# A change to a kernel

A Trainium2 kernel in Tile. Each change is traced through the code before it is run; then its result is given, and at the end why.

## The reference

~~~python
import math
import jax, jax.numpy as jnp
from jax import lax
import numpy as np
D_MODEL = 1024
BATCH = 1
SEQ = 512
DEPTH = 1
PLE_DIM = 256
HEAD_DIM = 64
A_Q_HEADS = 8
A_KV_HEADS = 2
A_GROUP = A_Q_HEADS // A_KV_HEADS
A_WINDOW = 128
B_HEADS = 8
B_PATTERNS = ((128, 1), (512, 4), (2048, 16))
N_HEADS_TOTAL = A_Q_HEADS + B_HEADS
A_Q = A_Q_HEADS * HEAD_DIM
A_KV = A_KV_HEADS * HEAD_DIM
B_W = B_HEADS * HEAD_DIM
D_IN = A_Q + 2 * A_KV + 3 * B_W
D_MIX = A_Q + B_W
D_FF = 2816
NUM_BUCKETS = 32
MAX_DISTANCE = 2048
BLOCK = 128
EPS = 1e-6
NEG_INF = -1e30
kernel_name = "hymba_swa_sink_dilated_macaron_layer"
def rms_norm(x, g):
    xf = x.astype(jnp.float32)
    y = xf * lax.rsqrt(jnp.mean(xf * xf, axis=-1, keepdims=True) + EPS)
    return (y * g.astype(jnp.float32)).astype(x.dtype)
def swiglu(x, w_gu, w_down):
    g, u = jnp.split(x @ w_gu, 2, axis=-1)
    return (jax.nn.silu(g) * u) @ w_down
def t5_bucket(dist):
    max_exact = NUM_BUCKETS // 2
    n = jnp.maximum(dist, 0)
    nf = jnp.maximum(n, 1).astype(jnp.float32)
    large = max_exact + (jnp.log(nf / max_exact) / math.log(MAX_DISTANCE / max_exact)
                         * (NUM_BUCKETS - max_exact)).astype(jnp.int32)
    large = jnp.minimum(large, NUM_BUCKETS - 1)
    return jnp.where(n < max_exact, n, large)
def banded_attention(q, k, v, rel_bias, max_dist, stride):
    n, L, hkv, grp, dh = q.shape
    bq = math.gcd(L, BLOCK)
    nb = L // bq
    nk = bq + max_dist
    pad = ((0, 0), (max_dist, 0), (0, 0), (0, 0))
    k_pad = jnp.pad(k, pad)
    v_pad = jnp.pad(v, pad)
    key_idx = jnp.arange(nb)[:, None] * bq + jnp.arange(nk)[None, :]
    kb = k_pad[:, key_idx]
    vb = v_pad[:, key_idx]
    qb = q.reshape(n, nb, bq, hkv, grp, dh)
    logits = jnp.einsum('nbqhgd,nbkhd->nbhgqk', qb, kb,
                        preferred_element_type=jnp.float32) * (dh ** -0.5)
    rel = jnp.arange(bq)[:, None] + max_dist - jnp.arange(nk)[None, :]
    bias = rel_bias[t5_bucket(rel * stride)].astype(jnp.float32)
    bias = bias.reshape(bq, nk, hkv, grp).transpose(2, 3, 0, 1)
    in_band = (rel >= 0) & (rel <= max_dist)
    key_pos = key_idx - max_dist
    valid = in_band[None] & (key_pos >= 0)[:, None, :]
    logits = jnp.where(valid[None, :, None, None], logits + bias, NEG_INF)
    m = jnp.max(logits, axis=-1)
    pr = jnp.exp(logits - m[..., None])
    s = jnp.sum(pr, axis=-1)
    o = jnp.einsum('nbhgqk,nbkhd->nbqhgd', pr, vb.astype(jnp.float32))
    o = o.reshape(n, L, hkv, grp, dh)
    m = m.transpose(0, 1, 4, 2, 3).reshape(n, L, hkv, grp)
    s = s.transpose(0, 1, 4, 2, 3).reshape(n, L, hkv, grp)
    return o, m, s
def to_classes(t, r):
    b, s = t.shape[:2]
    rest = t.shape[2:]
    t = jnp.moveaxis(t.reshape((b, s // r, r) + rest), 2, 1)
    return t.reshape((b * r, s // r) + rest)
def from_classes(t, b, r):
    n, L = t.shape[:2]
    rest = t.shape[2:]
    t = jnp.moveaxis(t.reshape((b, r, L) + rest), 1, 2)
    return t.reshape((b, L * r) + rest)
def sink_swa_gqa(q_a, k_a, v_a, sinks, rel_bias_a):
    b, s, _ = q_a.shape
    q = q_a.reshape(b, s, A_KV_HEADS, A_GROUP, HEAD_DIM)
    k = k_a.reshape(b, s, A_KV_HEADS, HEAD_DIM)
    v = v_a.reshape(b, s, A_KV_HEADS, HEAD_DIM)
    o, m, den = banded_attention(q, k, v, rel_bias_a, A_WINDOW - 1, 1)
    sink = sinks.reshape(A_KV_HEADS, A_GROUP).astype(jnp.float32)
    m_all = jnp.maximum(m, sink)
    scale = jnp.exp(m - m_all)
    total = den * scale + jnp.exp(sink - m_all)
    o = o * (scale / total)[..., None]
    return o.reshape(b, s, A_Q)
def dilated_mixture(q_b, k_b, v_b, rel_bias_b):
    b, s, _ = q_b.shape
    q = q_b.reshape(b, s, B_HEADS, 1, HEAD_DIM)
    k = k_b.reshape(b, s, B_HEADS, HEAD_DIM)
    v = v_b.reshape(b, s, B_HEADS, HEAD_DIM)
    outs, maxes, dens = [], [], []
    for window, dil in B_PATTERNS:
        o, m, den = banded_attention(to_classes(q, dil), to_classes(k, dil), to_classes(v, dil),
                                     rel_bias_b, window // dil, dil)
        outs.append(from_classes(o, b, dil))
        maxes.append(from_classes(m, b, dil))
        dens.append(from_classes(den, b, dil))
    m_stack = jnp.stack(maxes)
    m_all = jnp.max(m_stack, axis=0)
    w = jnp.exp(m_stack - m_all)
    num = jnp.sum(w[..., None] * jnp.stack(outs), axis=0)
    den_all = jnp.sum(w * jnp.stack(dens), axis=0)
    return (num / den_all[..., None]).reshape(b, s, B_W)
def setup_inputs(seed: int = 0) -> dict:
    key = jax.random.key(seed)
    ks = jax.random.split(key, 24)
    f32 = jnp.float32
    def w(k, shape, fan_in):
        return jax.random.normal(k, shape, f32) * (fan_in ** -0.5)
    def gain(k, shape):
        return 1.0 + 0.05 * jax.random.normal(k, shape, f32)
    def small(k, shape, scale=0.02):
        return scale * jax.random.normal(k, shape, f32)
    D = D_MODEL
    return {
        "x": jax.random.normal(ks[0], (BATCH, SEQ, D), f32),
        "p": jax.random.normal(ks[1], (DEPTH, BATCH, SEQ, PLE_DIM), f32),
        "rel_bias": small(ks[2], (NUM_BUCKETS, N_HEADS_TOTAL), 0.5),
        "ffn1_pre_g": gain(ks[3], (DEPTH, D)),
        "ffn1_w_gu": w(ks[4], (DEPTH, D, 2 * D_FF), D),
        "ffn1_w_down": w(ks[5], (DEPTH, D_FF, D), D_FF),
        "ffn1_post_g": gain(ks[6], (DEPTH, D)),
        "attn_pre_g": gain(ks[7], (DEPTH, D)),
        "w_in": w(ks[8], (DEPTH, D, D_IN), D),
        "b_in": small(ks[9], (DEPTH, D_IN)),
        "sinks": small(ks[10], (DEPTH, A_Q_HEADS), 0.5),
        "w_out": w(ks[11], (DEPTH, D_MIX, D), D_MIX),
        "b_out": small(ks[12], (DEPTH, D)),
        "attn_post_g": gain(ks[13], (DEPTH, D)),
        "ffn2_pre_g": gain(ks[14], (DEPTH, D)),
        "ffn2_w_gu": w(ks[15], (DEPTH, D, 2 * D_FF), D),
        "ffn2_w_down": w(ks[16], (DEPTH, D_FF, D), D_FF),
        "ffn2_post_g": gain(ks[17], (DEPTH, D)),
        "ple_pre_g": gain(ks[18], (DEPTH, D)),
        "w_ple_gate": w(ks[19], (DEPTH, D, D), D),
        "w_ple_proj": w(ks[20], (DEPTH, PLE_DIM, D), PLE_DIM),
        "ple_post_g": gain(ks[21], (DEPTH, D)),
    }
def reference(x, p, rel_bias, ffn1_pre_g, ffn1_w_gu, ffn1_w_down, ffn1_post_g,
              attn_pre_g, w_in, b_in, sinks, w_out, b_out, attn_post_g,
              ffn2_pre_g, ffn2_w_gu, ffn2_w_down, ffn2_post_g,
              ple_pre_g, w_ple_gate, w_ple_proj, ple_post_g):
    h = x
    splits = [A_Q, A_Q + A_KV, A_Q + 2 * A_KV, A_Q + 2 * A_KV + B_W, A_Q + 2 * A_KV + 2 * B_W]
    for i in range(DEPTH):
        f = swiglu(rms_norm(h, ffn1_pre_g[i]), ffn1_w_gu[i], ffn1_w_down[i])
        h = h + 0.5 * rms_norm(f, ffn1_post_g[i])
        z = rms_norm(h, attn_pre_g[i]) @ w_in[i] + b_in[i]
        q_a, k_a, v_a, q_b, k_b, v_b = jnp.split(z, splits, axis=-1)
        out_a = sink_swa_gqa(q_a, k_a, v_a, sinks[i], rel_bias[:, :A_Q_HEADS])
        out_b = dilated_mixture(q_b, k_b, v_b, rel_bias[:, A_Q_HEADS:])
        mix = jnp.concatenate([out_a, out_b], axis=-1).astype(x.dtype)
        att = mix @ w_out[i] + b_out[i]
        h = h + rms_norm(att, attn_post_g[i])
        f = swiglu(rms_norm(h, ffn2_pre_g[i]), ffn2_w_gu[i], ffn2_w_down[i])
        h = h + 0.5 * rms_norm(f, ffn2_post_g[i])
        gate = jax.nn.sigmoid(rms_norm(h, ple_pre_g[i]) @ w_ple_gate[i])
        e = p[i] @ w_ple_proj[i]
        h = h + rms_norm(gate * e, ple_post_g[i])
    return h
_drawn_inputs = setup_inputs
def setup_inputs(seed=0):
    import zlib
    import numpy as np
    out = dict(_drawn_inputs(seed))
    spreads = {}
    factors = {'sinks': 8.0,
     'ffn2_pre_g': 2.912,
     'ffn2_post_g': 4.168,
     'ple_pre_g': 19.184,
     'ple_post_g': 3.035}
    for name, (base, spread) in spreads.items():
        noise = np.random.default_rng([zlib.crc32(name.encode()), seed]).standard_normal(out[name].shape)
        drawn = base * np.exp(spread * noise) if base else spread * noise
        out[name] = __import__('jax').numpy.asarray(drawn.astype(out[name].dtype))
    for name, factor in factors.items():
        out[name] = (out[name] * factor).astype(out[name].dtype)
    return out
~~~

## The kernel

This version passes the check below. Parts that the changes do not touch are left out, as marked.

~~~python
import math
from contextlib import ExitStack
import numpy as np
import concourse.bass as bass
import concourse.tile as tile
from concourse import mybir
from concourse.masks import make_identity
from concourse._compat import with_exitstack
F32 = mybir.dt.float32
F32R = mybir.dt.float32r
AF = mybir.ActivationFunctionType
ALU = mybir.AluOpType
S, D, FF, DIN = 512, 1024, 2816, 2304
P, NT, NK, NFF = 128, 4, 8, 22
EPS = 1e-6
MASKED = -8e30
QA, KA, VA, QB, KB = 0, 4, 5, 6, 10
VB_COL = 1792
NPAIR, LAST = 11, 3
SUMS_AT = [3 + 3 * m // 2 for m in range(NPAIR)]
def _buckets(n):
    d = np.arange(n)
    nf = np.maximum(d, 1).astype(np.float32)
    large = 16 + (np.log(nf / np.float32(16)) / np.float32(math.log(2048 / 16)) * np.float32(16)).astype(np.int32)
    return np.where(d < 16, d, np.minimum(large, 31))
def bias_constants():
    b = _buckets(512)
    out = []
    for n in (640, 384):
        pick = np.zeros((32, n), np.float32)
        add = np.full((8, n), MASKED, np.float32)
        for r in range(n):
            d = r - 127 if r < n - 1 else -1
            if n == 640:
                c = int(0 <= d <= 128) + int(d >= 0 and d % 4 == 0) + int(d >= 0 and d % 16 == 0)
            else:
                c = int(0 <= d <= 127)
# ... lines 38 to 43 left out
def hybrid_layer(ctx: ExitStack, tc: tile.TileContext, x, p, rel_bias, ffn1_pre_g, ffn1_w_gu, ffn1_w_down,
# ... lines 45 to 48 left out
    pool = ctx.enter_context(tc.tile_pool(name="sb", bufs=1))
    hpool = ctx.enter_context(tc.tile_pool(name="hp", bufs=1))
    psp = ctx.enter_context(tc.tile_pool(name="ps", bufs=1, space=bass.MemoryType.PSUM))
    ctx.enter_context(tc.manual_schedule(engines={mybir.EngineType.PE}))
    def sb(shape, dt, name):
        return pool.tile(shape, dt, name=name, tag=name)
    def dram(ap, offset, dims):
        return bass.AP(tensor=ap.tensor, offset=offset, ap=dims)
    PS = psp.tile([P, 8, 512], F32, name="banks", tag="banks")
    XH = sb([P, NK, 512], F32R, "xh")
    XL = sb([P, NK, 512], F32R, "xl")
    H1 = sb([P, NFF, 512], F32R, "hb")
    WR = sb([P, 8, 1024], F32R, "wr")
    RAW = sb([P, 4, 1024], F32, "raw")
    FB = sb([P, 6656], F32, "fb")
    BC = sb([P, 3, 1024], F32, "bc")
# ... lines 65 to 76 left out
    def mm(o, l, r, start, stop, loose=False):
        nc.tensor.matmul(o, l, r, start=start, stop=stop, skip_group_check=loose)
    def f32(a):
        return a.bitcast(F32)
    cur = {}
    def lower(dt, name):
        cur["t"] = hpool.tile([P, NFF, 512], dt, name=name, tag="lower")
    def flat(a):
        return a.rearrange("p a b -> p (a b)")
    def ht(u):
        return flat(cur["t"][:, 2 * u:2 * u + 2, :]), flat(H1[:, 2 * u:2 * u + 2, :])
    ring = [(WR[:, 2 * i, :], WR[:, 2 * i + 1, :]) for i in range(4)]
    h1 = flat(H1)
    def half_slot(h, j):
        return h[:, j * 2048:j * 2048 + 1024], h[:, j * 2048 + 1024:j * 2048 + 2048]
    W = {}
    state = {"raw": 0, "h": {}, "lo": nc.vector}
    def source(key):
        kind, i = key[0], key[1]
        if kind in ("g1", "u1", "g2", "u2"):
            w = ffn1_w_gu if kind[1] == "1" else ffn2_w_gu
            off = (FF if kind[0] == "u" else 0) + i * P
            return dram(w, off, [[2 * FF, P], [P * 2 * FF, NK], [1, P]])
        if kind == "z":
            return dram(w_in, i * P, [[DIN, P], [P * DIN, NK], [1, P]])
        if kind == "vb":
            return dram(w_in, 2 * i * P * DIN + VB_COL, [[DIN, P], [P * DIN, 2], [1, 512]])
        w = {"o": w_out, "gate": w_ple_gate, "ple": w_ple_proj}[kind]
        return dram(w, i * P * D, [[D, P], [1, D]])
    def halves(v, first, step, n=2, w=512):
        a = v[:, first:first + 1]
        return bass.AP(tensor=a.tensor, offset=a.offset, ap=[a.ap[0], [step, n], [1, w]])
    def two(v):
        return v.rearrange("p (a b) -> p a b", a=2)
    def cut(src, hi, lo):
        nc.scalar.copy(hi, src)
        nc.vector.tensor_tensor(lo, src, f32(hi), op=ALU.subtract)
# ... lines 114 to 144 left out
    def prep(key, slot):
        if key[0][0] in "abAceB" and len(key[0]) == 2 and key[0] != "vb":
            return operand(key, slot)
        hi, lo = slot
        raw = RAW[:, state["raw"] % 4, :]
        state["raw"] += 1
        src = source(key)
        dst = raw
        if key[0] in ("g1", "u1", "g2", "u2", "z"):
            dst = raw.rearrange("p (k c) -> p k c", k=NK)
        elif key[0] == "vb":
            dst = raw.rearrange("p (k c) -> p k c", k=2)
        nc.sync.dma_start(dst, src)
        nc.scalar.copy(hi, raw)
        state["lo"].tensor_tensor(lo, raw, f32(hi), op=ALU.subtract)
        W[key] = slot
# ... lines 161 to 164 left out
    def in_x(slot):
        return any(slot is a for a in xslots)
    def pick(key):
        down = key[0][0] in "abcAeB" and key[0][1] in "12"
        second = down and key[0][0] in "acB"
        mine = free if down and not (second and key[1] >= NPAIR - LAST) else [a for a in free if not in_x(a)]
        if key[0] == "ple":
            mine = [a for a in free if in_x(a)]
        if second and NPAIR - LAST - 2 <= key[1] < NPAIR - LAST:
            mine = sorted(mine, key=lambda a: not in_x(a))
        if not mine:
# ... lines 176 to 179 left out
    def pump():
        while todo and free:
            slot = pick(todo[0])
            if slot is None:
                break
            prep(todo.pop(0), slot)
    def release(key):
        slot = W.pop(key)
        if any(slot is r for r in retired):
            gone(slot)
        else:
            free.append(slot)
        pump()
    gone_slots, after = [], []
    def gone(slot):
        gone_slots.append(slot)
        for need, more in list(after):
            if all(any(x is g for g in gone_slots) for x in need):
                after.remove((need, more))
                free.append(more)
    def retire(slot):
        retired.append(slot)
        if any(slot is f for f in free):
            free[:] = [f for f in free if f is not slot]
            gone(slot)
    def kview(slot, k):
        return slot[0][:, k * P:(k + 1) * P], slot[1][:, k * P:(k + 1) * P]
    def wstat(o, slot, k, cols, start, stop):
        wh, wl = kview(slot, k)
        mm(o, wh, XH[:, k, cols], start, False)
        mm(o, wh, XL[:, k, cols], False, False)
        mm(o, wl, XH[:, k, cols], False, stop)
    def xstat(outs, ah, al, wh, wl, start, stop):
        n = len(outs)
        for i in range(n):
            mm(outs[i], ah, wh[:, i * 512:(i + 1) * 512], start, False)
        for i in range(n):
            mm(outs[i], ah, wl[:, i * 512:(i + 1) * 512], False, False)
        for i in range(n):
            mm(outs[i], al, wh[:, i * 512:(i + 1) * 512], False, stop)
    def slot2(i):
        return PS[:, 2 * i:2 * i + 2, :]
    cnt = {"h": 0, "x": 0, "s": 0}
    def buf(kind):
        i = cnt[kind]
        cnt[kind] += 1
        base = {"x": 0, "h": 3}[kind] + i % 3
        return FB[:, base * 1024:(base + 1) * 1024]
    def col():
        i = cnt["s"] % 32
        cnt["s"] += 1
        return small[:, i:i + 1]
    def rstd(src, junk, half):
        ms, r = col(), col()
        nc.scalar.activation(junk, src, AF.Square, scale=1.0 / (16.0 if half else 32.0), accum_out=ms)
        nc.gpsimd.tensor_scalar(ms, ms, 4 * EPS if half else EPS, None, op0=ALU.add)
        nc.gpsimd.tensor_tensor(r, ms, neghalf, op=ALU.pow)
        return r
    def load_h(t, src=None, h=None):
        if h is None:
            h = buf("h")
        nc.sync.dma_start(h, (hd if src is None else src)[t * P:(t + 1) * P, :])
        return h
    def pre(t, h, gain, xs):
        with tc.high_priority():
            r = rstd(h, xs, False)
            nc.vector.scalar_tensor_tensor(xs, h, r, gain, op0=ALU.mult, op1=ALU.mult)
        return xs
    def post(t, f, gain, half, y, junk):
        h = state["h"].pop(t, None)
        if h is None:
            h = load_h(t, x if state.get("first") else None)
        with tc.high_priority():
            r = rstd(f, junk, half)
            nc.vector.tensor_tensor(y, f, gain, op=ALU.mult)
            nc.vector.scalar_tensor_tensor(h, y, r, h, op0=ALU.mult, op1=ALU.add)
        return h
    def store_h(t, h):
        nc.sync.dma_start(hd[t * P:(t + 1) * P, :], h)
    def transpose_x(t, xs, slot):
        ps = slot2(slot)
        for k in range(NK):
            nc.tensor.transpose(ps[:, k // 4, (k % 4) * P:(k % 4 + 1) * P], xs[:, k * P:(k + 1) * P], ident)
        cols = slice(t * P, (t + 1) * P)
        with tc.high_priority():
            for i in range(2):
                v = ps[:, i, :].rearrange("p (k c) -> p k c", k=4)
                xh, xl = XH[:, 4 * i:4 * i + 4, cols], XL[:, 4 * i:4 * i + 4, cols]
                nc.scalar.copy(xh, v)
                nc.vector.tensor_tensor(xl, v, f32(xh), op=ALU.subtract)
    def bcast(i, vec, n=1024, off=0):
        nc.sync.dma_start(BC[:, i, :n], dram(vec, off, [[0, P], [1, n]]))
        return BC[:, i, :n]
    def gu_half(ffn, ff, slot, cols, mid=None):
        ps = slot2(slot)
        for i, kind in enumerate("gu"):
            w = W[(kind + ffn, ff)]
            for k in range(NK):
                wstat(ps[:, i, cols], w, k, cols, k == 0, k == NK - 1)
            if i == 0 and cols.stop == 512:
                release(("g" + ffn, ff))
            if i == 0 and mid:
                mid()
    def gu_evac(ffn, ff, slot):
        ps = slot2(slot)
        v = flat(cur["t"])[:, (ff // 2) * 1024:(ff // 2 + 1) * 1024]
        h = two(v[:, 256:768]) if ff % 2 else halves(v, 0, 768, w=256)
        nc.scalar.activation(h, two(ps[:, 0, :]), AF.Silu)
        nc.vector.tensor_tensor(h, h, two(ps[:, 1, :]), op=ALU.mult)
        if ff % 2:
            nc.vector.tensor_tensor(v[:, 256:512], v[:, 256:512], v[:, 0:256], op=ALU.add)
            ends = halves(v, 0, 768, w=256)
            nc.vector.tensor_tensor(ends, ends, halves(v, 512, 0, w=256), op=ALU.add)
        return v[:, 256:257] if ff % 2 else v[:, 0:1]
    sums = {(n, m): tc.dram_tile([P, 2560], F32, name=f"sums{n}_{m}") for n in "12" for m in range(NPAIR)}
    def pair_raw(m):
        return FB[:, (m % 2) * 2048:(m % 2 + 1) * 2048]
    def touch(a, done):
        nc.vector.tensor_scalar(a, done, 1.0, None, op0=ALU.mult)
    def pair_load(n, m):
        w = ffn1_w_down if n == "1" else ffn2_w_down
        nc.gpsimd.dma_start(two(pair_raw(m)), dram(w, 2 * m * P * D, [[D, P], [P * D, 2], [1, D]]))
    def pair_sums(n, m):
        raw, o = pair_raw(m), FB[:, 4096:6656]
        b11, b12, b21, b22 = (raw[:, i * 512:(i + 1) * 512] for i in range(4))
        for i, (x1, x2, op) in enumerate(((b11, b22, ALU.add), (b21, b11, ALU.subtract), (b12, b22, ALU.subtract),
                                          (b11, b12, ALU.add), (b21, b22, ALU.add))):
            nc.vector.tensor_tensor(o[:, i * 512:(i + 1) * 512], x1, x2, op=op)
        nc.gpsimd.dma_start(sums[(n, m)][:, :], o)
    def gu_slot(ff):
        return {0: 0, 1: 2, 2: 3}.get(ff, (ff + 2) % 4)
    halfA, halfB, full = slice(0, 256), slice(256, 512), slice(0, 512)
    HEAD_FF = 3
    def gu_list(ffn):
        return [(kind + ffn, ff) for ff in range(NFF) for kind in "gu"]
    def down_list(n):
        keys = []
        for m in range(NPAIR):
            keys += ([("e" + n, m // 2)] if m % 2 == 0 else []) + [("b" + n, m), ("A" + n, m)]
        for m in range(NPAIR):
            keys += [("a" + n, m), ("c" + n, m), ("B" + n, m)]
        keys += [("ple", 0), ("ple", 1)]
        return keys
# ... lines 323 to 325 left out
    def load_p(n):
        nc.sync.dma_start(praw, dram(p, "12".index(n) * 256 * 256, [[256, P], [P * 256, 2], [1, 256]]))
    def transpose_p(n, bank):
        for k in range(2):
            for t in range(2):
                c = (2 * k + t) * P
                nc.tensor.transpose(bank[:, c:c + P], praw[:, t, k * P:(k + 1) * P], ident)
        nc.scalar.copy(eslot[n][:, 0:512], bank)
        nc.vector.tensor_tensor(eslot[n][:, 512:1024], bank, f32(eslot[n][:, 0:512]), op=ALU.subtract)
    def e_tile(n, t):
        ps = slot2(t)
        for k in range(2):
            c = (2 * k + t) * P
            w = W[("ple", k)]
            for j, (a, b) in enumerate(((0, w[0]), (0, w[1]), (512, w[0]))):
                for i in range(2):
                    mm(ps[:, i, :], eslot[n][:, a + c:a + c + P], b[:, i * 512:(i + 1) * 512], k + j == 0, k + j == 3)
# ... lines 343 to 350 left out
    def in_order():
        return tc.manual_schedule(engines={mybir.EngineType.Activation, mybir.EngineType.DVE})
    def warm(n):
        for _ in range(n):
            nc.tensor.transpose(PS[:, 0, 0:P], ident, ident)
# ... lines 356 to 397 left out
    def product(bank, i, x, xc, y, yc, start, stop):
        (xh, xl), (yh, yl) = x, y
        xs, ys = slice(xc + i * P, xc + (i + 1) * P), slice(yc, yc + 512)
        mm(bank[i], xh[:, xs], yh[:, ys], start, False, True)
        mm(bank[i], xh[:, xs], yl[:, ys], False, False, True)
        mm(bank[i], xl[:, xs], yh[:, ys], False, stop, True)
# ... lines 404 to 434 left out
        def m2(m, i, e=False):
            product(C21, i, W[("B" + n, m)], 768, W[("a" + n, m)], 0, False, e)
        def m3(m, i, e=False):
            product(C12, i, W[("B" + n, m)], 512, W[("c" + n, m)], 0, False, e)
        def m6(m, i, e=False):
            product(C22, i, W[("B" + n, m)], 0, W[("c" + n, m)], 512, False, e)
        def m7(m, i, e=False):
            product(C11, i, W[("B" + n, m)], 256, W[("a" + n, m)], 512, False, e)
        def done(m):
            for k in "acB":
                release((k + n, m))
# ... lines 446 to 484 left out
    def tables_load():
        nc.sync.dma_start(rb, rel_bias)
        for n, pick, add, h0, dst, base in tabs:
            nc.sync.dma_start(BC[0:32, 0, base:base + n], pick)
            nc.sync.dma_start(BC[0:8, 2, base:base + n], add)
        nc.sync.dma_start(br, b_in.rearrange("(f c) -> f c", c=P))
        nc.sync.dma_start(psink, dram(sinks, 0, [[0, P], [1, 8]]))
        nc.vector.tensor_scalar(nsink, psink, -1.0, None, op0=ALU.mult)
# ... lines 493 to 508 left out
    def tr_first(t):
        if t >= 2:
            transpose_x(t, xss.pop(t), 1)
        if t == 3:
            tables_load()
# ... lines 514 to 517 left out
    def first_extra():
        for a in slots1:
            retire(a)
        assert not todo
        lower(F32R, "heads")
        for j in range(4):
            prep(("vb", j), half_slot(flat(cur["t"]), 1 + j))
        state["lo"] = nc.gpsimd
        todo.extend([("z", f) for f in (QB, KB, QB + 1, KB + 1, QB + 2, KB + 2, QB + 3, KB + 3, KA, VA, 0, 1, 2, 3)])
        todo.extend([("o", f) for f in (6, 7, 0, 1)])
    xss = {}
    def finish1(t):
        y = buf("x")
        h = post(t, flat(slot2(t)), g_post, True, y, y)
        store_h(t, h)
        xss[t] = pre(t, h, g_pre, y)
    def between_parts(t):
        transpose_x(t - 2, xss.pop(t - 2), t - 2)
# ... lines 536 to 538 left out
    def first(fn):
        def run(*a):
            with tc.high_priority():
                return fn(*a)
        return run
    def sooner(fn):
        def run(*a):
            with tc.high_priority(offset=400):
                return fn(*a)
        return run
# ... lines 549 to 551 left out
    def vtile(t):
        return (H0, H1)[t % 2][:, 2 * (t // 2):2 * (t // 2) + 2, :].rearrange("p a (h s c) -> p (a h) s c", s=2, c=64)
# ... lines 554 to 580 left out
    MH, ML = H0[:, 6:14, :], H1[:, 6:14, :]
    VAT = H0[:, 4:6, :].rearrange("p a (b g s c) -> p (a b) g s c", b=2, g=2, s=2)
# ... lines 583 to 586 left out
    def heads(a):
        return a.rearrange("p (h c) -> p h c", h=2)
    def tab(s):
        if s >= 4:
            return FB[:, 5888:6400] if s % 2 == 0 else FB[:, 1792:2304]
        return FB[:, 5632:6656] if s % 2 == 0 else FB[:, 4608:5632]
    def pa(s, j):
        base = (s % 2) * 4096 + j * 896
        return FB[:, base:base + 896]
    def load_tab(s):
        if s < 4:
            nc.sync.dma_start(tab(s).rearrange("p (h c) -> p h c", h=2),
                              dram(tbb, 2 * s * 640, [[1, P], [640, 2], [1, 512]]))
        else:
            nc.sync.dma_start(tab(s).rearrange("p (h c) -> p h c", h=2),
                              dram(tba, 2 * (s - 4) * 384, [[1, P], [384, 2], [1, 256]]))
    def z_mm(f, bank, k0, k1):
        for k in range(k0, k1):
            wstat(PS[:, bank, :], W[("z", f)], k, full, k == 0, k == NK - 1)
        if k1 == NK:
            release(("z", f))
    OWN = [slice(0, 64), slice(64, 128)]
    @sooner
    def q_evac(s, f, bank):
        q = heads(qslot[s % 2])
        for j in range(2):
            nc.scalar.activation(q[OWN[j], j, :], PS[OWN[j], bank, :], AF.Identity, bias=bfeat[OWN[j], f:f + 1])
        for j in range(2):
            nc.vector.scalar_tensor_tensor(q[OWN[1 - j], j, :], PS[OWN[j], bank, :], bfeat[OWN[j], f:f + 1],
                                           f32(q[OWN[j], j, :]), op0=ALU.add, op1=ALU.subtract)
    @sooner
    def k_evac(slot, f, bank):
        kh, kl = heads(slot[0]), heads(slot[1])
        for j in range(2):
            nc.scalar.activation(kh[OWN[j], j, :], PS[OWN[j], bank, :], AF.Identity, bias=bfeat[OWN[j], f:f + 1])
        for j in range(2):
            nc.vector.scalar_tensor_tensor(kl[OWN[j], j, :], PS[OWN[j], bank, :], bfeat[OWN[j], f:f + 1],
                                           f32(kh[OWN[j], j, :]), op0=ALU.add, op1=ALU.subtract)
        for kk in (kh, kl):
            for j in range(2):
                nc.sync.dma_start(f32(kk[OWN[1 - j], j, :]), f32(kk[OWN[j], j, :]))
    @sooner
    def va_evac(bank):
        raw = FB[:, 3072:3584]
        nc.scalar.activation(raw, PS[:, bank, :], AF.Identity, bias=bfeat[:, VA:VA + 1])
        return raw
    def va_transpose(raw, bank):
        for t in range(NT):
            nc.tensor.transpose(PS[:, bank, t * P:(t + 1) * P], raw[:, t * P:(t + 1) * P], ident)
        v = PS[:, bank, :].rearrange("p (t g c) -> p t g c", t=4, g=2)
        nc.scalar.copy(VAT[:, :, :, 0, :], v)
        nc.vector.tensor_tensor(VAT[:, :, :, 1, :], v, f32(VAT[:, :, :, 0, :]), op=ALU.subtract)
    OFFB = [0, 128, 384, 768]
    def back(a, c0, c1):
        v = a[:, c0:c1]
        return bass.AP(tensor=v.tensor, offset=v.offset + c1 - c0 - 1, ap=[v.ap[0], [-1, c1 - c0]])
    def stats(n):
        i = cnt.setdefault("st", 0)
        cnt["st"] += 1
        return small[:, 32 + (i % 8) * 4:32 + (i % 8) * 4 + n]
    def qk_b(s, j):
        q, kh, kl = heads(qslot[s % 2])[:, j, :], heads(kslot[s % 2][0])[:, j, :], heads(kslot[s % 2][1])[:, j, :]
        Pm = FB[:, j * 1280:(j + 1) * 1280]
        tb = tab(s)[:, j * 512:(j + 1) * 512]
        nm, rs = stats(4), stats(4)
        for i in range(NT):
            w = max(256, (i + 1) * P)
            o = (PS[:, 3, 0:256], PS[:, 3, 256:512], PS[:, 4, 0:384], PS[:, 5, :])[i]
            qi = q[:, i * P:(i + 1) * P]
            mm(o, qi, kh[:, :w], True, False)
            mm(o, qi, kl[:, :w], False, True)
        for i in range(NT):
            o = (PS[:, 3, 0:256], PS[:, 3, 256:512], PS[:, 4, 0:384], PS[:, 5, :])[i]
            n = (i + 1) * P
            pi = Pm[:, OFFB[i]:OFFB[i] + n]
            nc.vector.tensor_tensor_reduce(out=pi, in0=o[:, :n], in1=back(tb, 0, (i + 1) * P), scale=-0.125,
                                           scalar=3.0e38, op0=ALU.add, op1=ALU.min, accum_out=nm[:, i:i + 1])
            nc.scalar.activation(pi, pi, AF.Exp, bias=nm[:, i:i + 1], scale=-1.0, accum_out=rs[:, i:i + 1])
        nc.vector.reciprocal(rs, rs)
        for i in range(NT):
            pi = Pm[:, OFFB[i]:OFFB[i] + (i + 1) * P]
            nc.vector.tensor_scalar(pi, pi, rs[:, i:i + 1], None, op0=ALU.mult)
    def tr_b(s, j):
        Pm = FB[:, j * 1280:(j + 1) * 1280]
        def blk(i, kb):
            return Pm[:, OFFB[i] + kb * P:OFFB[i] + (kb + 1) * P]
        hi, lo = pt_b[(2 * s + j) % 3]
        for kb, bank, base in ((2, 2, -256), (0, 6, 0), (1, 7, -128), (3, 7, 0)):
            for i in range(kb, NT):
                c = base + i * P
                nc.tensor.transpose(PS[:, bank, c:c + P], blk(i, kb), ident)
        bh, bl = ptb2[0][:, (j % 2) * 256:(j % 2 + 1) * 256], ptb2[1][:, (j % 2) * 256:(j % 2 + 1) * 256]
        split(PS[:, 2, 0:256], bh, bl)
        split(flat(PS[:, 6:8, :]), hi, lo)
        return hi, lo, bh, bl
    def pv_b(s, j, pt):
        hi, lo, bh, bl = pt
        h = 2 * s + j
        o = PS[:, 2, :]
        parts = [(0, hi, 0, 512, 0), (1, hi, 512, 384, 128), (2, bh, 0, 256, 256), (3, hi, 896, 128, 384)]
        n = 0
        for kb, t, c, w, oc in parts:
            v = vtile(kb)[:, h, :, :].rearrange("p s c -> p (s c)")
            for src in ((hi, lo) if kb != 2 else (bh, bl)):
                mm(o[:, oc:oc + w], v, src[:, c:c + w], n == 0, n == 7)
                n += 1
        b_evac(s, j, o)
    @first
    def b_evac(s, j, o):
        tmp = FB[0:64, 3072 + j * 1024:3072 + j * 1024 + 512]
        raw = FB[j * 64:(j + 1) * 64, 2560:3072]
        nc.scalar.copy(tmp, o[64:128, :])
        nc.vector.tensor_tensor(raw, o[0:64, :], tmp, op=ALU.add)
        if j == 1:
            mix_split(s)
    @first
    def mix_split(s):
        raw = FB[:, 2560:3072]
        nc.scalar.copy(MH[:, s, :], raw)
        nc.vector.tensor_tensor(ML[:, s, :], raw, f32(MH[:, s, :]), op=ALU.subtract)
    @first
    def split(v, hi, lo):
        nc.scalar.copy(hi, v)
        nc.vector.tensor_tensor(lo, v, f32(hi), op=ALU.subtract)
    BLK = [(0, 0), (1, 0), (1, 1), (2, 1), (2, 2), (3, 2), (3, 3)]
    def qk_a(s, j):
        g = (s - 4) // 2
        h = 2 * (s - 4) + j
        q, kh, kl = heads(qslot[s % 2])[:, j, :], heads(kslot[0][0])[:, g, :], heads(kslot[0][1])[:, g, :]
        Pm = pa(s, j)
        tb = tab(s)[:, j * 256:(j + 1) * 256]
        nm, rs = stats(4), stats(4)
        es = stats(4)
        def sview(i):
            return PS[:, 4 + i // 2, (i % 2) * 256:(i % 2 + 1) * 256]
        for i in range(NT):
            k0 = max(0, i - 1) * P
            qi = q[:, i * P:(i + 1) * P]
            mm(sview(i), qi, kh[:, k0:k0 + 256], True, False)
            mm(sview(i), qi, kl[:, k0:k0 + 256], False, True)
        for i in range(NT):
            n = 128 if i == 0 else 256
            c = 0 if i == 0 else i * 256 - 128
            pi = Pm[:, c:c + n]
            nc.vector.tensor_tensor_reduce(out=pi, in0=sview(i)[:, :n], in1=back(tb, 0, n), scale=-0.125,
                                           scalar=nsink[:, h:h + 1], op0=ALU.add, op1=ALU.min,
                                           accum_out=nm[:, i:i + 1])
            nc.scalar.activation(pi, pi, AF.Exp, bias=nm[:, i:i + 1], scale=-1.0, accum_out=rs[:, i:i + 1])
        nc.scalar.activation(es, nm, AF.Exp, bias=psink[:, h:h + 1])
        nc.vector.tensor_tensor(rs, rs, es, op=ALU.add)
        nc.vector.reciprocal(rs, rs)
        for i in range(NT):
            n = 128 if i == 0 else 256
            c = 0 if i == 0 else i * 256 - 128
            pi = Pm[:, c:c + n]
            nc.vector.tensor_scalar(pi, pi, rs[:, i:i + 1], None, op0=ALU.mult)
    PTA = [ht(10), ht(8)]
    def tr_a(s, n):
        blks = range(0, 4) if n == 0 else range(4, 7)
        for b in blks:
            for j in range(2):
                c = (b - blks[0]) * 256 + j * P
                nc.tensor.transpose(PS[:, 6 + c // 512, c % 512:c % 512 + P], pa(s, j)[:, b * P:(b + 1) * P], ident)
        w = len(blks) * 256
        v = flat(PS[:, 6:8, :])[:, :w]
        hi, lo = PTA[n][0][:, :w], PTA[n][1][:, :w]
        split(v, hi, lo)
    def pv_a(s):
        g = (s - 4) // 2
        for n, (i, kb) in enumerate(BLK):
            o = PS[:, 2 + i // 2, (i % 2) * 256:(i % 2 + 1) * 256]
            v = VAT[:, kb, g, :, :].rearrange("p s c -> p (s c)")
            hi, lo = PTA[0] if n < 4 else PTA[1]
            c = (n % 4) * 256
            first = kb == max(0, i - 1)
            mm(o, v, hi[:, c:c + 256], first, False)
            mm(o, v, lo[:, c:c + 256], False, kb == i)
        a_evac(s, 2 if s == 7 else 1)
    @first
    def a_evac(s, parts):
        n = 4 // parts
        for q in range(parts):
            ov = flat(PS[:, 2:4, :])[:, q * n * 256:(q + 1) * n * 256]
            tmp = FB[0:64, 3072 + q * n * 256:3072 + (q + 1) * n * 256]
            cols = slice(q * n * P, (q + 1) * n * P)
            raw = FB[:, 2560:3072][:, cols]
            nc.scalar.copy(tmp, ov[64:128, :])
            for j in range(2):
                def pick(a):
                    return a.rearrange("p (i h c) -> p i h c", i=n, h=2)[:, :, j, :]
                nc.vector.tensor_tensor(raw[OWN[j], :].rearrange("p (i c) -> p i c", i=n), pick(ov[0:64, :]),
                                        pick(tmp), op=ALU.add)
            nc.scalar.copy(MH[:, s, cols], raw)
            nc.vector.tensor_tensor(ML[:, s, cols], raw, f32(MH[:, s, cols]), op=ALU.subtract)
    wslot = [0, 2, 3, 1]
    order = [(m, 4 + m) for m in range(4)] + [(m, m - 4) for m in range(4, 8)]
    def out_part(t, m, halves=(0, 1)):
        ps = slot2(wslot[t])
        cols = slice(t * P, (t + 1) * P)
        w = W[("o", order[m][1])]
        c = slice(halves[0] * 512, halves[-1] * 512 + 512)
        xstat([ps[:, i, :] for i in halves], MH[:, m, cols], ML[:, m, cols], w[0][:, c], w[1][:, c], m == 0, m == 7)
    def q_at(s, f):
        return lambda b: q_evac(s, f, b)
    def k_at(slot, f):
        return lambda b: k_evac(slot, f, b)
    def va_all(bank):
        raw = va_evac(bank)
        return lambda: va_transpose(raw, bank)
    units = []
    for s in range(4):
        units += [(KB + s, k_at(kslot[s % 2], KB + s)), (QB + s, q_at(s, QB + s))]
    units += [(KA, k_at(kslot[0], KA)), (0, q_at(4, 0)), (VA, va_all), (1, q_at(5, 1)), (2, q_at(6, 2)), (3, q_at(7, 3))]
    def filling():
        late = None
        for n, (f, ev) in enumerate(units):
            z_mm(f, n % 2, 0, 4)
            if late:
                late()
            yield
            z_mm(f, n % 2, 4, 8)
            late = ev(n % 2)
            yield
        for i in range(2):
            for m in range(4):
                out_part(0, m, (i,))
            yield
        for n, (t, m) in enumerate([(0, 4), (0, 5)] + [(1, m) for m in range(6)] + [(0, 6), (1, 6)]):
            out_part(t, m)
            if n % 2 and n != 7:
                yield
    fills = filling()
    def fill():
        next(fills, None)
    load_tab(0)
    load_tab(1)
    for _ in range(7):
        fill()
    heads_b = [(s, j) for s in range(4) for j in range(2)]
    pts = {}
    for n, (s, j) in enumerate(heads_b):
        qk_b(s, j)
        if j == 1 and s < 2:
            load_tab(s + 2)
        if n >= 2:
            pv_b(*heads_b[n - 2], pts.pop(n - 2))
        fill()
        if n >= 1:
            pts[n - 1] = tr_b(*heads_b[n - 1])
        fill()
    load_tab(4)
    for s in range(4, 8):
        qk_a(s, 0)
        if s == 4:
            pv_b(*heads_b[6], pts.pop(6))
        else:
            tr_a(s - 1, 0)
        fill()
        if s == 4:
            pts[7] = tr_b(*heads_b[7])
            load_tab(5)
        qk_a(s, 1)
        if s < 6:
            load_tab(s + 2)
        if s > 4:
            tr_a(s - 1, 1)
        fill()
        if s == 4:
            pv_b(*heads_b[7], pts.pop(7))
            prep(("o", 4), ht(0))
            prep(("o", 5), ht(1))
        else:
            pv_a(s - 1)
    o23 = [ht(7), ht(9)]
    for i, a in enumerate(o23):
        retire(a)
        prep(("o", 2 + i), a)
    b_o = bcast(2, b_out)
    tr_a(7, 0)
    fill()
    tr_a(7, 1)
    fill()
    pv_a(7)
    fill()
    state["lo"] = nc.vector
    todo.extend(gu_list("2") + down_list("2"))
    free.append((flat(H1[:, 16:18, :]), flat(H1[:, 20:22, :])))
    after.append((o23, (flat(H1[:, 14:16, :]), flat(H1[:, 18:20, :]))))
    pump()
    xss = {}
    def out_post(t):
        ps = flat(slot2(wslot[t]))
        a = buf("x")
        with tc.high_priority():
            nc.vector.tensor_tensor(a, ps, b_o, op=ALU.add)
        h = post(t, a, g_post, False, a, ps)
        store_h(t, h)
        xss[t] = pre(t, h, g_pre, a)
    for t in range(NT):
        for m in range(7 if t < 2 else 0, 8):
            out_part(t, m)
            if t == NT - 1 and m in (0, 3):
                transpose_x(m // 3, xss.pop(m // 3), wslot[m // 3])
            if t == NT - 1:
                f = order[m][1]
                if f not in (4, 5):
                    release(("o", f))
                else:
                    W.pop(("o", f))
        out_post(t)
    def tr_second(t):
        if t >= 2:
            transpose_x(t, xss.pop(t), 1)
    free.extend(half_slot(h1, j) for j in range(3))
    pump()
    lower(F32, "hidden2")
    ffn("2", tr_second, lambda: None)
    g_post = bcast(0, ffn2_post_g)
    g_pre = bcast(1, ple_pre_g)
    def last_extra():
        assert not todo
        lower(F32R, "gates")
        for k in range(5):
            prep(("gate", k), half_slot(flat(cur["t"]), k))
        todo.extend([("gate", k) for k in range(5, 8)])
    xss, xbuf = {}, {}
    def finish2(t):
        y = xbuf[t] = buf("x")
        h = post(t, flat(slot2(t)), g_post, True, y, y)
        store_h(t, h)
        xss[t] = pre(t, h, g_pre, y)
    down("2", last_extra, finish2, between_parts)
    g_ple = bcast(2, ple_post_g)
    ybuf = [xbuf[1], xbuf[1], xbuf[2], xbuf[3]]
    es = [RAW[:, i, :] for i in range(NT)]
    for t in range(NT):
        nc.sync.dma_start(es[t], ed[t * P:(t + 1) * P, :])
    for t in range(NT):
        ps = flat(slot2(t))
        cols = slice(t * P, (t + 1) * P)
        y, h = ybuf[t], load_h(t)
        last = t == NT - 1
        parts = [slice(0, 512), slice(512, 768), slice(768, 1024)] if last else [slice(0, 512), slice(512, 1024)]
        total = None
        for n, c in enumerate(parts):
            o = PS[:, 0, 0:256] if n == 2 else ps[:, c]
            for k in range(NK):
                wh, wl = W[("gate", k)]
                mm(o, XH[:, k, cols], wh[:, c], k == 0, False)
                mm(o, XH[:, k, cols], wl[:, c], False, False)
            if t < 3 and n == 0:
                transpose_x(t + 1, xss.pop(t + 1), t + 1)
            for k in range(NK):
                mm(o, XL[:, k, cols], W[("gate", k)][0][:, c], False, k == NK - 1)
            nc.scalar.activation(y[:, c], o, AF.Sigmoid)
            nc.vector.tensor_tensor(y[:, c], y[:, c], es[t][:, c], op=ALU.mult)
            ms = col()
            if last:
                nc.vector.tensor_tensor_reduce(out=o, in0=y[:, c], in1=y[:, c], scale=1.0 / D,
                                               scalar=EPS if n == 0 else total, op0=ALU.mult, op1=ALU.add,
                                               accum_out=ms)
            else:
                nc.scalar.activation(o, y[:, c], AF.Square, scale=1.0 / 32.0, accum_out=ms)
                nc.gpsimd.tensor_scalar(ms, ms, EPS if n == 0 else total, None, op0=ALU.add)
            nc.vector.tensor_tensor(y[:, c], y[:, c], g_ple[:, c], op=ALU.mult)
            total = ms
        r = col()
        nc.gpsimd.tensor_tensor(r, total, neghalf, op=ALU.pow)
        for c in (slice(0, 512), slice(512, 1024)):
            nc.vector.scalar_tensor_tensor(h[:, c], y[:, c], r, h[:, c], op0=ALU.mult, op1=ALU.add)
            nc.sync.dma_start(out[t * P:(t + 1) * P, c], h[:, c])
_INS = ['x', 'p', 'rel_bias', 'ffn1_pre_g', 'ffn1_w_gu', 'ffn1_w_down', 'ffn1_post_g', 'attn_pre_g', 'w_in', 'b_in',
        'sinks', 'w_out', 'b_out', 'attn_post_g', 'ffn2_pre_g', 'ffn2_w_gu', 'ffn2_w_down', 'ffn2_post_g',
        'ple_pre_g', 'w_ple_gate', 'w_ple_proj', 'ple_post_g']
def build(nc, shapes):
    args, arrays = [], {}
    for name, a in shapes:
        args.append(nc.dram_tensor(f"in_{name}_dram", a.shape, mybir.dt.from_np(a.dtype), kind="ExternalInput").ap())
        arrays[f"in_{name}_dram"] = a
    args.append(nc.dram_tensor("out_0_dram", (S, D), F32, kind="ExternalOutput").ap())
    with tile.TileContext(nc, schedule_with_timeline_sim=True) as tc:
        hybrid_layer(tc, *args)
    return arrays
def kernel(**inputs):
    import concourse.bacc as bacc
    from concourse.bass_utils import run_bass_kernel_spmd
    named = []
    for name in _INS:
        a = np.ascontiguousarray(inputs[name])
        if name == 'p':
            a = a.reshape(S, 256)
        elif name != 'rel_bias':
            a = a.reshape(a.shape[1:])
        named.append((name, np.ascontiguousarray(a)))
    named += list(zip(('pick_b', 'add_b', 'pick_a', 'add_a'), bias_constants()))
    nc = bacc.Bacc("TRN2", target_bir_lowering=False, num_devices=1)
    arrays = build(nc, named)
    r = run_bass_kernel_spmd(nc, [arrays], core_ids=[0])
    return r.results[0]["out_0_dram"].reshape(1, S, D)
~~~

## The check

Each version is built for the chip and then run in the instruction-level simulator with its race detector on. The run must end, and the outputs must be finite and agree with the reference within bounds. A version can fail by a data race, a semaphore race, a deadlock, NaN or inf, wrong values, a read of memory that it has not written, or a refusal by the build. The simulator fills memory that was never written with NaN and refuses most reads of bytes that still belong to an earlier tile. Tile gives a tile its slot at its first write; tiles of one tag take their slots in the order in which the code first writes them, while other ready work may be reordered; a deadlock over slots is found when the kernel is built.

## Change 1, to the kernel above

~~~diff
--- before.py
+++ after.py
@@ -811,10 +811,11 @@
             for m in range(4):
                 out_part(0, m, (i,))
             yield
-        for n, (t, m) in enumerate([(0, 4), (0, 5)] + [(1, m) for m in range(6)] + [(0, 6), (1, 6)]):
-            out_part(t, m)
-            if n % 2 and n != 7:
-                yield
+        for parts in (((0, 4),), ((0, 5),), ((1, 0), (1, 1)), ((1, 2), (1, 3)), ((1, 4), (1, 5)),
+                      ((0, 6), (1, 6), (2, 0), (2, 1), (2, 2))):
+            for t, m in parts:
+                out_part(t, m)
+            yield
     fills = filling()
     def fill():
         next(fills, None)
@@ -839,12 +840,14 @@
         qk_a(s, 0)
         if s == 4:
             pv_b(*heads_b[6], pts.pop(6))
+            load_tab(5)
         else:
+            if s > 5:
+                pv_a(s - 2)
             tr_a(s - 1, 0)
         fill()
         if s == 4:
             pts[7] = tr_b(*heads_b[7])
-            load_tab(5)
         qk_a(s, 1)
         if s < 6:
             load_tab(s + 2)
@@ -855,16 +858,17 @@
             pv_b(*heads_b[7], pts.pop(7))
             prep(("o", 4), ht(0))
             prep(("o", 5), ht(1))
-        else:
-            pv_a(s - 1)
     o23 = [ht(7), ht(9)]
     for i, a in enumerate(o23):
         retire(a)
         prep(("o", 2 + i), a)
     b_o = bcast(2, b_out)
+    fill()
+    pv_a(6)
     tr_a(7, 0)
     fill()
     tr_a(7, 1)
+    fill()
     fill()
     pv_a(7)
     fill()
@@ -883,7 +887,7 @@
         store_h(t, h)
         xss[t] = pre(t, h, g_pre, a)
     for t in range(NT):
-        for m in range(7 if t < 2 else 0, 8):
+        for m in range((7, 7, 3, 0)[t], 8):
             out_part(t, m)
             if t == NT - 1 and m in (0, 3):
                 transpose_x(m // 3, xss.pop(m // 3), wslot[m // 3])
~~~

### Trace

1. The diff, hunk by hunk.
 - `filling()` tail: four groups become six, with new parts (2,0), (2,1), (2,2). It touches PSUM pairs by `wslot`, MH/ML and `W[("o", ..)]`.
 - Loop over s: `load_tab(5)` moves from after `tr_b(*heads_b[7])` to before it, touching FB. `pv_a(s - 2)` is added for s = 6, 7 before `tr_a(s - 1, 0)`, touching banks 2-3, PTA and FB 2560:4096.
 - `pv_a(s - 1)` at the loop's end is removed.
 - After the loop: a fill and `pv_a(6)` come before `tr_a(7, 0)`, and one more fill follows `tr_a(7, 1)`.
 - Output loop: the first m becomes (7, 7, 3, 0)[t].

2. Fill counts. There are 14 units at two yields each, so segments 1-28, and the two half passes of t = 0 are 29 and 30. After the change 31 = (0,4), 32 = (0,5), 33 = (1,0),(1,1), 34 = (1,2),(1,3), 35 = (1,4),(1,5), 36 = (0,6),(1,6),(2,0..2). Calls: 7 before the heads, 16 in the b loop (23), 8 in the s loop (31), then 32 before `pv_a(6)`, 33 after `tr_a(7, 0)`, 34 and 35 after `tr_a(7, 1)`, and 36 after `pv_a(7)`. All 36 run.

3. Is each MH row written before its out_part? (0,4) is the second fill of s = 7. `pv_a(4)` runs at s = 6 and `pv_a(5)` early in s = 7, so MH row 4 is ready for segment 31 and row 5 for segment 32. (1,4),(1,5) come later still. Row 6 comes from `pv_a(6)` after segment 32, before segment 36. Rows 0-2 come from the b heads. Row 7 is used only in the final loop, after `pv_a(7)`. Weights: m = 6 maps to ("o", 2), made by the `o23` prep before segment 32; m = 0, 1, 2 map to ("o", 4), 5, 6, which segment 29 already uses. No gap there.

4. Does the m coverage stay complete? t = 0: 0-3, 4, 5, 6, then 7. t = 1: 0-5, 6, then 7. t = 2: 0-2, then 3-7. t = 3: 0-7. Each starts with m == 0 and stops with m == 7, once per bank. Complete.

5. PSUM. t = 2 uses wslot 3, banks 6-7. Their last users are the transposes of `tr_a(7, 1)`, whose `split` readers are traced before segment 36. t = 1 uses banks 4-5, whose last readers belong to `qk_a(7, 1)`, before segment 33. `pv_a` keeps to banks 2-3; `qk_a` uses 4-5, `tr_a` 6-7 and z or t = 0 banks 0-1. The last `tr_b` and `pv_b` uses of bank 2 are in s = 4. No new sharing.

6. PTA = ht(10), ht(8): could `tr_a` overwrite it before `pv_a` reads? s = 5 writes both halves for 4; s = 6 runs `pv_a(4)` and then `tr_a(5, 0)`; s = 7 runs `pv_a(5)` and then `tr_a(6, 0)`; after the loop `pv_a(6)` precedes `tr_a(7, 0)`. Each read precedes the overwrite in trace order, and Tile orders tracked accesses. The `o23` prep writes ht(7), ht(9), rows 14-15 and 18-19, while PTA is rows 20-21 and 16-17; no overlap.

7. FB during the delayed `pv_a`: `a_evac` writes 2560:4096. `pa` is 0:1792 (even s) or 4096:5888 (odd); the a tables are 5888:6400 and 1792:2304. These are disjoint.

8. The moved `load_tab(5)`. For s = 5, `tab` returns `FB[:, 1792:2304]`. Which live data lies there at s = 4? `qk_b` stores `Pm = FB[:, j * 1280:(j + 1) * 1280]`; for heads_b[7] = (3, 1) that is FB 1280:2560. It is written at n = 7 of the b loop. That loop's `tr_b` calls reach only heads_b[6], since `pts[n - 1]` at n = 7 is pts[6]. So Pm of (3, 1) is still unread when s = 4 begins.

9. Order at s = 4 now: `qk_a(4, 0)` (FB 0:896), `pv_b(*heads_b[6], ..)`, `load_tab(5)`, fill, `pts[7] = tr_b(*heads_b[7])`. Does `pv_b(6)` read that Pm? No, it reads PT tiles and writes FB 2560 and up. Does anything rewrite Pm between the load and `tr_b`? The fill does not. So the DMA into 1792:2304 is traced before the transposes that read it, and Tile's dependencies enforce precisely that order: the transposes wait for the table. This is ordered, hence no race.

10. Extent. FB 1792:2304 is Pm offset 512:1024. With `OFFB = [0, 128, 384, 768]`, block (i=2, kb=1) is 512:640, (2, 2) is 640:768, (3, 0) is 768:896 and (3, 1) is 896:1024. All four are transposed by `tr_b(3, 1)`, so they now carry the bias table in place of normalised probabilities, for query rows 256-511 of that head.

11. Magnitude. The table rows come from `tba`, element [p, h, c] = row value at p + c. In `bias_constants` the n = 384 array starts as `MASKED` = -8e30, and r below 127 has d < 0, outside `0 <= d <= 127`. The lines that fill `add` and combine it in `tables` are left out. The -0.125 scale in `qk_a` needs such a mask in the loaded table. At p = 0, c from 0 to 126 is masked, so the four blocks hold many -8e30 entries.

12. Following it: `pv_b` sums products of about 1e31 to 1e32, finite below 3.4e38. `mix_split` puts them in MH row 3, and w_out gives att around 1e31. In `out_post`, `rstd` runs `AF.Square` with scale 1/32: (about 1e30) squared is about 1e60, beyond fp32, so inf lands in the PSUM junk output and in `ms`. `pow` would turn inf into 0, so the attention term would vanish from h and the final rows could be finite yet wrong. Inf appears on the way first.

13. Weighing: segments, PTA, banks and coverage all close. The fault is `load_tab(5)` overwriting unread Pm of head (3, 1), certain on every schedule. The forecast is inf in the squares of `rstd` on the way; wrong finite values are the second possibility, if only the output were judged.

Verdict before the run: it produces NaN or inf (chance of passing: 3 in 100).

### Result

The version produced NaN or inf.

~~~text
NonfiniteError: dt.float32@fb_72_set+1024:[[6656, 128], [1, 1024]]_acted has 131072 nonfinite elements, 100%
~~~

## Trying a fix

Steps 8 to 12 found it. `FB` 1024:2048 is the second `buf("x")` slot, which `rstd` squares; 128 × 1024 is all 131072 elements. The early `load_tab(5)` is the trigger. It must follow `tr_b(*heads_b[7])`, Pm's last reader, and precede `qk_a(5, 0)`.

~~~diff
--- before.py
+++ after.py
@@ -841,5 +841,4 @@
         if s == 4:
             pv_b(*heads_b[6], pts.pop(6))
-            load_tab(5)
         else:
             if s > 5:
@@ -849,4 +848,5 @@
         if s == 4:
             pts[7] = tr_b(*heads_b[7])
+            load_tab(5)
         qk_a(s, 1)
         if s < 6:
~~~

The transposes of head (3, 1) read `FB` 1792:2304 before the table lands, and `qk_a(5, 0)` still finds its table. At s = 4, `qk_a(4, 1)` keeps to 896:1792 and `tab(4)`, so nothing overwrites the table. Fill counts, output coverage, PTA order and banks close as steps 2 to 7 hold. The risk left is a fault in the delayed `pv_a` or segment 36 that the inf hid, perhaps through a left-out line; it seems small. Chance of passing: 93 in 100.

The patched version passed the check.

The run confirms that the table load was the one fault that failed the check; it was not run on a chip. The patch cures it and gives up only the earlier place of `load_tab(5)`. The six fill groups, the delayed `pv_a` and the segment 36 parts passed together, so no hunk of them is proven alone. The printed `load_tab` calls show no other place to mend.

## Why change 1 failed

The deciding rule, from the code's order and the way Tile keeps it: the last read of Pm must be traced before its bytes are reloaded. Before the change `load_tab(5)` stood after `pts[7] = tr_b(*heads_b[7])`, and that place alone protected the four blocks. A chip would read the same table as probabilities and be harmed (not run).

The trace in hindsight. Steps 8 to 10 decided it: the unread Pm, the columns of the load, and the trace order that makes the loss certain.

The recount gives 28 + 2 + 6 = 36 segments and 7 + 16 + 8 + 5 = 36 fill calls, and the four overwritten blocks match `OFFB`. Step 11 rested partly on left-out lines of `bias_constants` and `tables`; the fully nonfinite tile makes its mask value likely. The first result settles step 13's doubt: a nonfinite value is met on the way. Step 12's remark that `pow` would yield 0 and leave finite rows stays not run. The patched version keeps the fills, PTA order and m coverage that steps 2 to 7 closed.

To carry over. When a load or another write into a hand-carved region of one shared tile moves earlier, list every view whose columns overlap its destination and confirm that the last read of the values each one holds at that point is still traced before it, since Tile keeps the order that the code writes for such overlapping accesses.
